# Two-layer block: hybrid attention-convolution mixer, state-space mixer, modulated norms and gated FFNs

A Trainium2 kernel in Tile, and a series of changes to it. Each change is traced through the code, then its result is given.

The kernel runs `mixer0`, `ffn(0)`, `mixer1` and `ffn(1)` over 512 latent and 256 context tokens of width 1024. Operands are split into a high and a low part, and `mm3` adds three products in PSUM. Weights come in by DMA through the four-slot `raw` ring, are split by ScalarE and VectorE, and land in rings cut from two large SBUF tiles, `arena_r` (`R`) and `arena_f` (`F`). These rings are plain column ranges, reused in the order in which the code is traced: dependency tracking orders overlapping accesses by that order, so a slot reused too soon in the code gives wrong data rather than a stall. Most row sums for the norms come from ScalarE squares with `accum_out`; the squares themselves go to `junk`, which in the printed lines serves only as their output.

## The inputs

The reference program's inputs, by name, type and shape:

~~~text
x: float32 [1, 512, 1024]
c: float32 [1, 1024]
ctx: float32 [1, 256, 1024]
c_ctx: float32 [1024]
mod_w: float32 [2, 1024, 6144]
mod_b: float32 [2, 6144]
norm_w: float32 [2, 4, 1024]
ffn_w_up: float32 [2, 1024, 5632]
ffn_conv_w: float32 [2, 3, 5632]
ffn_w_down: float32 [2, 2816, 1024]
hyb_w_in: float32 [1, 1024, 2208]
mla_q_norm: float32 [1, 384]
mla_kv_norm: float32 [1, 256]
mla_w_uq: float32 [1, 384, 768]
mla_w_ukv: float32 [1, 256, 1024]
sconv_w: float32 [1, 3, 512]
hyb_w_out: float32 [1, 1024, 1024]
ssd_w_in: float32 [1, 1024, 5184]
ssd_conv_w: float32 [1, 3, 3072]
ssd_conv_b: float32 [1, 3072]
ssd_a_log: float32 [1, 2, 32]
ssd_dt_bias: float32 [1, 2, 32]
ssd_d: float32 [1, 32]
ssd_norm: float32 [1, 2048]
ssd_w_out: float32 [1, 2048, 1024]
~~~

## The kernel

This version passes the check below. Parts that the changes do not touch are left out, as marked.

~~~python
from contextlib import ExitStack
import numpy as np
import concourse.bass as bass
import concourse.tile as tile
from concourse import mybir
F32 = mybir.dt.float32
F32R = mybir.dt.float32r
BF16 = mybir.dt.bfloat16
AF = mybir.ActivationFunctionType
ALU = mybir.AluOpType
AX = mybir.AxisListType
D = 1024
NL = 512
NC = 256
NT = NL + NC
DFF = 2816
NPAIR = DFF // 128
EPS = 1e-6
KB = 256
SCALE = float((64 + 32) ** -0.5)
LAT, CTX = (0, NL), (NL, NT)
SEGS = (LAT, CTX)
class Ring:
    def __init__(self, arena, offs, size):
        self.a, self.offs, self.size, self.i = arena, list(offs), size, 0
    def __call__(self, n=None):
        o = self.offs[self.i % len(self.offs)]
        self.i += 1
        n = self.size if n is None else n
        assert n <= self.size, (n, self.size)
        return self.a[:, o:o + n]
def ring(arena, off, size, n):
    return Ring(arena, [off + j * size for j in range(n)], size)
class Bump:
    def __init__(self, arena, off, end):
        self.a, self.o, self.end = arena, off, end
    def __call__(self, n):
        o = self.o
        self.o += n
        assert self.o <= self.end, (self.o, self.end)
        return self.a[:, o:o + n]
    def ring(self, size, n):
        o = self.o
        self.o += size * n
        assert self.o <= self.end, (self.o, self.end)
        return ring(self.a, o, size, n)
class HT:
    def __init__(self, arena, nk, lat, ctx=None):
        self.t = {}
        for k in range(nk):
            for i in range(2):
                if lat is not None:
                    o = lat + (2 * k + i) * NL
                    self.t[i, k, 0] = arena[:, o:o + NL]
                if ctx is not None:
                    o = ctx + (2 * k + i) * NC
                    self.t[i, k, 1] = arena[:, o:o + NC]
    def __call__(self, i, k, c0, c1):
        if c0 < NL:
            return self.t[i, k, 0][:, c0:c1]
        return self.t[i, k, 1][:, c0 - NL:c1 - NL]
class HT2(HT):
    def __init__(self, tiles):
        self.tiles = tiles
    def __call__(self, i, k, c0, c1):
        return self.tiles[i][k][:, c0:c1]
class Kern:
    def __init__(self, tc, io, out, stop=None, taps=None):
        self.tc, self.nc, self.io, self.out, self.stop, self.dbg = tc, tc.nc, io, out, stop, taps or {}
        self.fill = None
    def act(self, out, in_, func=AF.Identity, **kw):
        self.nc.scalar.activation(out=out, in_=in_, func=func, **kw)
    def ts(self, out, in0, s1, op0=ALU.mult, s2=None, op1=None, eng=None):
        kw = dict(out=out, in0=in0, scalar1=s1, scalar2=s2, op0=op0)
        if op1 is not None:
            kw["op1"] = op1
        (eng or self.nc.vector).tensor_scalar(**kw)
    def stt(self, out, in0, s, in1, op0, op1):
        self.nc.vector.scalar_tensor_tensor(out=out, in0=in0, scalar=s, in1=in1, op0=op0, op1=op1)
    def tt(self, out, a, b, op, eng=None):
        (eng or self.nc.vector).tensor_tensor(out=out, in0=a, in1=b, op=op)
    def dma(self, out, in_):
        self.nc.sync.dma_start(out=out, in_=in_)
    def banks(self, p, t):
        self.P = Ring(self.psa, [512 * j for j in p], 1024)
        self.T = Ring(self.psa, [512 * j for j in t], 512)
    def mm(self, out, a, b, start, stop):
        self.nc.tensor.matmul(out, a, b, start=start, stop=stop)
    def mm3(self, out, a, b, start, stop):
        self.mm(out, a[0], b[0], start, False)
        self.mm(out, a[0], b[1], False, False)
        self.mm(out, a[1], b[0], False, stop)
    def tr(self, out, in_):
        self.nc.tensor.transpose(out, in_, self.ident)
    def split(self, src, hi, lo):
        self.act(hi, src, AF.Copy)
        self.tt(lo, src, hi, ALU.subtract)
    def load(self, src, n, **rr):
        r = self.raw(n)
        self.dma(r.rearrange(**rr) if rr else r, src)
        return r
    def loadw(self, src, n, rg, pat=None, **dims):
        r = self.raw(n)
        self.dma(r.rearrange(pat, **dims) if pat else r, src)
        hl = rg(2 * n)
        self.split(r, hl[:, :n], hl[:, n:])
        return hl[:, :n], hl[:, n:]
    def small(self, n):
        t = self.smallr[self.si % len(self.smallr)]
        self.si += 1
        return t[:, :n]
    def rstd(self, ss, n):
        g = self.nc.gpsimd
        w = ss.shape[1]
        r = self.small(w)
        self.ts(r, ss, 1.0 / n, ALU.mult, EPS, ALU.add, eng=g)
        self.tt(r, r, self.mh[:, :w], ALU.pow, eng=g)
        return r
    def sumsq(self, x):
        ss = self.small(1)
        self.act(self.junk[:, :x.shape[1]], x, AF.Square, accum_out=ss)
        return ss
    def tap(self, name, ap, where=None):
        if name in self.dbg:
            d = self.dbg[name]
            self.dma(d if where is None else d[where], ap if ap.dtype == F32 else ap.bitcast(F32))
    def build(self):
        tc = self.tc
        with ExitStack() as ctx:
            pool = ctx.enter_context(tc.tile_pool(name="sb", bufs=1))
            psum = ctx.enter_context(tc.tile_pool(name="ps", bufs=1, space=bass.MemoryType.PSUM))
            self.psa = psum.tile([128, 4096], F32, name="psum")
            self.banks((0, 2, 4), (6, 7))
            dram = ctx.enter_context(tc.tile_pool(name="dr", bufs=1, space=bass.MemoryType.DRAM))
            self.NR, self.NF = 124 * KB, 81 * KB + 192
            self.R = pool.tile([128, self.NR], F32R, name="arena_r")
            self.F = pool.tile([128, self.NF], F32, name="arena_f")
            self.junk = pool.tile([128, 1024], BF16, name="junk")
            self.xd = dram.tile([NT, D], F32, name="x_dram")
            self.ad = dram.tile([32, 1024], F32, name="a_dram")
            self.yd = dram.tile([2 * D, NL], F32, name="y_dram")
            b = Bump(self.F, 0, self.NF)
            cst = self.cst = b(664)
            self.ident, self.ones, self.sel, self.triF, self.triB = (cst[:, j * 128:(j + 1) * 128] for j in range(5))
            self.mh = cst[:, 640:664]
            colp = b(64)
            self.colA = {(n, c): colp[:, (n * 2 + c) * 16:(n * 2 + c) * 16 + 8] for n in range(2) for c in range(2)}
            self.colB = {(n, c): colp[:, (n * 2 + c) * 16 + 8:(n * 2 + c) * 16 + 16] for n in range(2) for c in range(2)}
            self.scc = b(16)
            self.modb = b(96)
            self.nwc = b(32)
            self.fcw = b(264)
            self.qkvw = b(5)
            self.scw = b(12)
            self.gcol = b(3)
            self.ss6 = b(6)
            self.keep = b(8)
            self.smallr = [b(6) for _ in range(24)]
            self.si = 0
            self.macc = b.ring(1024, 2)
            self.gwr = b.ring(1024, 2)
            self.raw = b.ring(1024, 4)
            self.fb = b.o
            self.res = {}
            self.mixer0()
            if self.stop == "mix0":
                return
            self.ffn(0)
            if self.stop == "ffn0":
                return
            self.mixer1()
            if self.stop == "mix1":
                return
            self.ffn(1)
    def mod_step(self, acc, r, c, k):
        s = self.scc[:, c * 8 + k:c * 8 + k + 1]
        if k == 0:
            self.ts(acc, r, s)
        else:
            self.stt(acc, r, s, acc, ALU.mult, ALU.add)
    def mod_cols(self, parts, l, j, c):
        ps = self.T()
        for f in range(8):
            for i, (acc, sel) in enumerate(parts):
                self.mm(ps[:, f:f + 1], acc[:, f * 128:(f + 1) * 128], sel, i == 0, i == len(parts) - 1)
        self.mod_fin(ps[:, :8], l, j, c)
    def mod_fin(self, ps, l, j, c):
        n = j // 3
        b = self.modb[:, l * 48 + j * 8:l * 48 + j * 8 + 8]
        if j % 3 == 0:
            self.tt(self.colB[n, c], ps, b, ALU.add)
        else:
            t = self.colA[n, c]
            self.tt(t, ps, b, ALU.add)
            self.stt(t, t, 1.0, self.nwc[:, l * 16 + n * 8:l * 16 + n * 8 + 8], ALU.add, ALU.mult)
    def mod_g(self, acc, l, j):
        ps = self.P()
        for h in range(2):
            self.mm(ps[:, h * 512:(h + 1) * 512], self.ones, acc[:, h * 512:(h + 1) * 512], True, True)
        b = self.raw()
        self.dma(b, self.io["mod_b"][l:l + 1, j * D:(j + 1) * D].to_broadcast([128, D]))
# ... lines 202 to 222 left out
    def set_fill(self, chunks):
        def gen():
            for l, j, conds in chunks:
                yield from self.mod_chunk(l, j, conds)
        self.drain()
        self.fill = gen()
    def pump(self, n=1):
        for _ in range(n):
            if self.fill is None:
                return
            try:
                next(self.fill)
            except StopIteration:
                self.fill = None
    def drain(self):
        while self.fill is not None:
            self.pump()
    def norm_tok(self, xn, x):
        r = self.rstd(self.sumsq(x), D)
        self.ts(xn, x, r)
    def to_hT(self, xns, hT, c0, n, c, tmp, par=0):
        A, B = self.colA[n, c], self.colB[n, c]
        w = 128 * len(xns)
        for f in range(8):
            ps = self.T(w)
# ... lines 248 to 255 left out
    def gemm_fm(self, ps, w, hT, nk=8, segs=SEGS):
        for c0, c1 in segs:
            for k in range(nk):
                self.mm3(ps[:, c0:c1], [w[i][:, k * 128:(k + 1) * 128] for i in range(2)],
                         [hT(i, k, c0, c1) for i in range(2)], k == 0, k == nk - 1)
    def taps(self, y, u, wc, segs):
        for c0, c1 in segs:
            self.stt(y[:, c0 + 1:c1], u[:, c0:c1 - 1], wc[:, 0:1], y[:, c0 + 1:c1], ALU.mult, ALU.add)
            self.stt(y[:, c0:c1 - 1], u[:, c0 + 1:c1], wc[:, 2:3], y[:, c0:c1 - 1], ALU.mult, ALU.add)
    def mixer0(self):
# ... lines 266 to 271 left out
        G = [b(512) for _ in range(3)]
# ... lines 273 to 282 left out
        O32 = b.ring(256, 2)
        hT = HT(R, 8, 0, 32 * KB)
        wb = 48 * KB
        W = ring(R, wb, 2048, 3)
        cb = 72 * KB
        b = Bump(R, cb, 124 * KB)
        cnb = [b(2 * NT) for _ in range(5)]
        cn = [[t[:, i * NT:(i + 1) * NT] for t in cnb] for i in range(2)]
        cq, ck = HT2([cn[i][0:3] for i in range(2)]), HT2([cn[i][3:5] for i in range(2)])
        kpb = b.o
        Kp = [[b(NT) for i in range(2)] for e in range(2)]
        rest = b.o
        WK = b.ring(512, 2)
        mixb = [R[:, o:o + 2 * NT] for o in (wb + 1536, wb + 1536 + 2 * NT, wb + 1536 + 4 * NT, b.o)]
        b(2 * NT)
        WQ = ring(R, wb, 768, 2)
        mixA = [[t[:, i * NT:(i + 1) * NT] for t in mixb] for i in range(2)]
        V = [R[:, t * 1024:(t + 1) * 1024] for t in range(6)]
        Q = ring(R, 6144, 2 * NT, 2)
        PT = ring(R, 6144 + 4 * NT, 1024, 3)
        dma(self.scc, io["cc"])
        dma(self.cst, io["cst"])
        xsrc = [io["x"][t * 128:(t + 1) * 128, :] for t in range(4)] + \
               [io["ctx"][t * 128:(t + 1) * 128, :] for t in range(2)]
        self.act(self.scc, self.scc, AF.Silu)
        scb = tmp(512), tmp(512)
        for k in range(8):
            for c in range(2):
                self.act(scb[k // 4][:, (k % 4) * 128 + c * 64:(k % 4) * 128 + (c + 1) * 64], self.ones[:, :64], AF.Copy,
                         scale=self.scc[:, c * 8 + k:c * 8 + k + 1])
        cw = []
        xq = [0]
        def next_x():
            t = xq[0]
            xq[0] += 1
            dma(xs[t], xsrc[t])
            self.norm_tok(xs[t], xs[t])
        xl = F[:, fb:fb + 4096].rearrange("p (t f) -> p t f", t=4)
        for j in (1, 0):
# ... lines 322 to 343 left out
            for f in range(8):
                self.mm(pc[:, 2 * f:2 * f + 2], row[:, f * 128:(f + 1) * 128], sel, True, True)
            pc = pc.rearrange("p (f c) -> p c f", c=2)
            for c in range(2):
                self.mod_fin(pc[:, c, :], 0, j, c)
        WX = Ring(R, [kpb, kpb + 2048, wb], 2048)
        W.i = 1
        with self.tc.issue_after(md.ins):
            cw = [self.loadw(io["hyb_w"][j], 1024, WX) for j in range(3)]
            for _ in range(2):
                next_x()
        A, B = self.colA[0, 0], self.colB[0, 0]
# ... lines 356 to 391 left out
        def rows(g, n):
            ps = self.T()
            for t in range(6):
                self.mm(ps[:, t:t + 1], sqs[g][:, t * 128:(t + 1) * 128], self.ones[:, 0:1], True, True)
            ss = self.small(6)
            self.act(ss, ps[:, :6], AF.Copy)
            return self.rstd(ss, n)
        def rbc(r):
            ps = self.P(NT)
            dg = tmp()
            for t in range(6):
                self.ts(dg[:, t * 128:(t + 1) * 128], self.ident, r[:, t:t + 1])
                self.mm(ps[:, t * 128:(t + 1) * 128], self.ones, dg[:, t * 128:(t + 1) * 128], True, True)
            return ps
        def proj(j):
            w = self.loadw(io["hyb_w"][j], 1024, W)
            ps = self.P(NT)
            self.gemm_fm(ps, w, hT)
            return ps
# ... lines 411 to 426 left out
        for c0, c1 in SEGS:
            self.mm(pk[:, c0:c1], self.sel, t[:, c0:c1], True, True)
        for e in range(2):
            sl = slice(64, 128) if e == 0 else slice(0, 64)
# ... lines 431 to 438 left out
            gc = tmp()
            self.act(gc, ps, AF.Copy)
            self.pump(2)
            ps = proj(7 + 3 * j)
            u = tmp()
            self.tt(u, ps, gc, ALU.mult)
            y = conv32[j]
            wc = self.scw[:, 3 * j:3 * j + 3]
            self.act(y, u, scale=wc[:, 1:2])
            self.taps(y, u, wc, SEGS)
            self.pump(2)
            ps = proj(8 + 3 * j)
            self.tt(y, ps, y, ALU.mult)
            self.pump(3)
        self.drain()
        psa = self.psa
        PS, PQ, PO, PTp = Ring(psa, [0], 1536), Ring(psa, [1536], NT), Ring(psa, [2560], 512), Ring(psa, [3072, 3584], 512)
        wv = self.loadw(io["uv"], 1024, ring(R, wb, 2048, 1))
        pv = Ring(psa, [0, 512, 1024, 1536], 512)
        for t in range(6):
            ps = pv()
            for k in range(2):
                self.mm3(ps, [ck(i, k, t * 128, (t + 1) * 128) for i in range(2)],
                         [wv[i][:, k * 512:(k + 1) * 512] for i in range(2)], k == 0, k == 1)
            v4 = V[t].rearrange("p (h i d) -> p h i d", h=8, i=2)
            p3 = ps.rearrange("p (h d) -> p h d", h=8)
            self.act(v4[:, :, 0, :], p3, AF.Copy)
            self.tt(v4[:, :, 1, :], p3, v4[:, :, 0, :], ALU.subtract)
        def key_proj(p):
            w = self.loadw(io["uk"][p], 256, WK)
            ps = PQ()
            self.gemm_fm(ps, w, ck, nk=2)
            k32 = K32()
            self.act(k32, ps, AF.Copy)
            return k32
        def key_rows(k32, e):
            sl = slice(0, 64) if e == 0 else slice(64, 128)
            self.act(Kp[e][0][sl], k32[sl], AF.Copy)
            self.tt(Kp[e][1][sl], k32[sl], Kp[e][0][sl], ALU.subtract, eng=nc.gpsimd)
        def q_head(h):
            w = self.loadw(io["uq"][h], 384, WQ)
            ps = PQ()
            self.gemm_fm(ps, w, cq, nk=3)
            q32 = Q32()
            self.tt(q32, ps, Geff[h % 2], ALU.mult)
            q = Q()
            self.act(q[:, :NT], q32, AF.Copy)
            self.tt(q[:, NT:], q32, q[:, :NT], ALU.subtract, eng=nc.gpsimd)
            return q[:, :NT], q[:, NT:]
        def scores(h, part, q):
# ... lines 489 to 491 left out
            for i in range(2):
                t = 2 * part + i
                a = [q[j][:, t * 128:(t + 1) * 128] for j in range(2)]
                for c0, c1 in (SEGS if i == 0 else SEGS[::-1]) if part < 2 else (CTX,):
                    o = i * n + (c0 - (NT - n) if i == 0 or part == 2 else (c0 - NL if c0 else NC))
                    self.mm3(ps[:, o:o + c1 - c0], a, [kp[j][:, c0:c1] for j in range(2)], True, True)
            nm, sm, ri = self.small(2), self.small(2), self.small(2)
            nc.vector.tensor_reduce(out=nm, in_=ps.rearrange("p (i n) -> p i n", i=2), axis=AX.X, op=ALU.max, negate=True)
            p = Pr(2 * n)
            for i in range(2):
                self.act(p[:, i * n:(i + 1) * n], ps[:, i * n:(i + 1) * n], AF.Exp, bias=nm[:, i:i + 1],
                         accum_out=sm[:, i:i + 1])
            nc.vector.reciprocal(ri, sm)
            for i in range(2):
                self.ts(p[:, i * n:(i + 1) * n], p[:, i * n:(i + 1) * n], ri[:, i:i + 1])
            return p
        def values(h, part, p):
            n = NT if part < 2 else NC
            po = PO(256)
            kts = range(6) if part < 2 else (4, 5)
            def col(i, kt):
                if part == 2:
                    return i * n + (kt - 4) * 128
                return i * n + (kt * 128 if i == 0 else ((kt - 4) * 128 if kt >= 4 else NC + kt * 128))
            for kk in range(0, len(kts), 2):
                pt = PTp()
                for k in range(2):
# ... lines 519 to 525 left out
                for k in range(2):
                    kt = kts[kk + k]
                    v = V[kt][:, h * 128:(h + 1) * 128]
                    self.mm(po, v, hi[:, k * 256:(k + 1) * 256], kt == kts[0], False)
                    self.mm(po, v, lo[:, k * 256:(k + 1) * 256], False, kt == kts[-1])
            t = O32()
            sl = slice(0, 64) if h % 2 == 0 else slice(64, 128)
            self.act(t[0:64], po[64:128], AF.Copy)
            self.tt(m32[sl, part * 256:(part + 1) * 256], po[0:64], t[0:64], ALU.add)
        k32 = key_proj(0)
        qs = {0: q_head(0)}
# ... lines 537 to 540 left out
        for u, (h, part) in enumerate(units):
            if part == 0 and h + 1 < 8:
                qs[h + 1] = q_head(h + 1)
            if part == 1 and h % 2 == 1 and h < 7:
                k32 = key_proj((h + 1) // 2)
                key_rows(k32, 0)
            if u + 1 < len(units):
                prob[u + 1] = scores(*units[u + 1], qs[units[u + 1][0]])
            if part == 1 and h % 2 == 1 and h < 7:
                key_rows(k32, 1)
            values(h, part, prob.pop(u))
            if part == 2 and h % 2 == 1:
                self.split(m32, mixA[0][h // 2], mixA[1][h // 2])
                self.tap("attn", m32, h // 2)
        for j in range(4):
            self.tap("conv", conv32[j], j)
        b = Bump(R, cb, kpb)
        mixC = [[None] * 4, [None] * 4]
        for j in range(4):
            for i in range(2):
                mixC[i][j] = b(NT)
            self.split(conv32[j], mixC[0][j], mixC[1][j])
        cend = b.o
        mix = HT2([mixC[i] + mixA[i] for i in range(2)])
        wo0 = Ring(R, [k * 1024 for k in range(8)], 1024)
        wo1 = Ring(R, [32 * KB + k * 1024 for k in range(4)] + [kpb, cend, rest, wb], 1024)
        b = Bump(F, fb, self.NF)
        xn = [b(1024) for _ in range(6)]
        m0 = [b(512) for _ in range(6)]
        dr = b.ring(1024, 1)
        order = [4, 5, 6, 7, 0, 1, 2, 3]
        def wo_half(hf, rg):
            ws = []
            for kk in range(0, 8, 2):
                r = self.raw()
                r3 = r.rearrange("p (k c) -> p k c", k=2)
                src = io["hyb_o"][order[kk] * 128:(order[kk] + 2) * 128, hf * 512:(hf + 1) * 512]
                dma(r3, src.rearrange("(k p) c -> p k c", p=128))
                for k in range(2):
                    hl = rg()
                    self.split(r[:, k * 512:(k + 1) * 512], hl[:, :512], hl[:, 512:])
                    ws.append((hl[:, :512], hl[:, 512:]))
            return ws
        WO = Ring(psa, [512 * j for j in range(6)], 512)
        def wo_tile(t, ws):
            ps = WO()
            for k in range(8):
                self.mm3(ps, [mix(i, k, t * 128, (t + 1) * 128) for i in range(2)], ws[k], k == 0, k == 7)
            return ps
        w0 = wo_half(0, wo0)
        ss0 = [self.ss6[:, t:t + 1] for t in range(6)]
        for t in range(6):
            ps = wo_tile(t, w0)
            self.act(self.junk[:, :512], ps, AF.Square, accum_out=ss0[t])
            self.act(m0[t], ps, AF.Copy)
        w1 = wo_half(1, wo1)
        hT2 = HT(R, 8, 0, 32 * KB)
        tm2 = ring(F, dr.offs[0], 512, 2)
        for t in range(6):
            c = 0 if t < 4 else 1
            ps = wo_tile(t, w1)
            dma(xn[t], xsrc[t])
            self.finish_mixer(t, c, 0, [(m0[t], ss0[t]), (ps, self.sumsq(ps))], xn[t], dr())
            self.norm_tok(xn[t], xn[t])
            if t == 3:
                self.to_hT(xn[:4], hT2, 0, 1, 0, tm2)
        self.hT = hT2
        self.rest_hT = lambda: self.to_hT(xn[4:], hT2, NL, 1, 1, tm2, par=1)
        self.upw = [kpb + 1024, wb, wb + 2048]
        self.set_fill([(0, 5, (0, 1)), (1, 1, (0, 1)), (1, 0, (0, 1)), (1, 4, (0,)), (1, 3, (0,))])
    def finish_mixer(self, t, c, l, halves, x, d, pre=None):
        g = self.nc.gpsimd
        ss = self.small(1)
        self.tt(ss, halves[0][1], halves[1][1], ALU.add, eng=g)
        if pre is not None:
            self.tt(ss, ss, pre, ALU.mult, eng=g)
            self.tt(ss, ss, pre, ALU.mult, eng=g)
        r = self.rstd(ss, D)
        if pre is not None:
            self.tt(r, r, pre, ALU.mult, eng=g)
        g = self.res[l, 2, c]
        for hf in range(2):
            s = slice(hf * 512, (hf + 1) * 512)
            self.stt(d[:, s], halves[hf][0], r, g[:, s], ALU.mult, ALU.mult)
        self.tt(x, x, d, ALU.add)
        self.dma(self.xd[t * 128:(t + 1) * 128, :], x)
        self.tap("x%d" % l, x, slice(t * 128, (t + 1) * 128))
    def ffn(self, l):
        io, R, F, fb = self.io, self.R, self.F, self.fb
        last = l == 1
        ntt = 4 if last else 6
        segs = SEGS[:1] if last else SEGS
        n = NL if last else NT
        hT = self.hT
        W = Ring(R, self.upw, 2048)
        b = Bump(R, 0 if last else 64 * KB, self.NR)
        gt = [b(2 * NT) for _ in range(4)]
        wd = Ring(R, [24 * KB, 32 * KB, 40 * KB] if last else [88 * KB, 96 * KB, 114 * KB], 2048)
        b = Bump(F, fb, self.NF)
        macc = [b(1024) for _ in range(6)]
        tmp = b.ring(NT, 4)
        xr = b.ring(1024, 2)
        groups, p = [], 0
        for g in (2, 2, 3, 3, 3, 3, 3, 3):
            groups.append(list(range(p, p + g)))
            p += g
        head = {}
        parts = ((0, 256), (256, 512)) if last else SEGS
        for j in (0, NPAIR, 1):
            head[j] = self.loadw(io["ffn_up"][l * 44 + j], 1024, W), self.P(n)
            self.gemm_fm(head[j][1], head[j][0], hT, segs=parts[:1])
        self.rest_hT()
        for j in (0, NPAIR, 1):
# ... lines 654 to 668 left out
        def pair(p):
            ya = up(p)
            yg = up(NPAIR + p)
            self.act(ya, ya, AF.Silu)
            self.tt(ya, ya, yg, ALU.mult)
            g = gt[p % 4]
            self.split(ya, g[:, :n], g[:, NT:NT + n])
        def down_w(p):
            wds[p] = self.loadw(io["ffn_down"][l, p * 128:(p + 1) * 128, :], 1024, wd)
        def down(gi):
            grp = groups[gi]
            for t in range(ntt):
# ... lines 681 to 689 left out
                else:
                    self.tt(macc[t], ps, macc[t], ALU.add)
                if gi == len(groups) - 1:
                    finish(t)
                    if not last and t == 3:
                        self.to_hT(macc[:4], hT, 0, 0, 0, tmp)
        def finish(t):
# ... lines 697 to 703 left out
            self.tap("xf%d" % l, m, slice(t * 128, (t + 1) * 128))
            if last:
                self.dma(self.out[t * 128:(t + 1) * 128, :], m)
            else:
# ... lines 708 to 710 left out
        for p in groups[0]:
            pair(p)
            down_w(p)
        for gi in range(len(groups)):
            nxt = groups[gi + 1] if gi + 1 < len(groups) else []
            for p in nxt[:1]:
                pair(p)
            if not nxt:
                self.drain()
            down(gi)
            for p in nxt:
                if p != nxt[0]:
                    pair(p)
                down_w(p)
        self.rest_hT = lambda: self.to_hT(macc[4:], hT, NL, 0, 1, tmp, par=1)
    def mixer1(self):
        nc, io, R, F, fb = self.nc, self.io, self.R, self.F, self.fb
        dma, pool = self.dma, self.nc.gpsimd
        def v3(a, m):
            return a.rearrange("p (m d) -> p m d", m=m)
        hT = self.hT
        b = Bump(R, 48 * KB, self.NR)
        W = b.ring(2048, 3)
        XHL = b.ring(2048, 2)
        Ch = [b(NL) for _ in range(2)]
        Bt = [b(NT) for _ in range(2)]
        Mr = b.ring(1024, 2)
        Sr = b.ring(1024, 2)
        XW = b.ring(1024, 2)
        b = Bump(F, fb, fb + 5888)
        wst, etot = b(384), b(384)
        exA, bias = b(256), b(256)
        o = b.o
        dtt = [b(384) for _ in range(6)]
        b.o = o
        Rt = b.ring(1024, 3)
        S32 = b(512)
# ... lines 748 to 757 left out
        CB = [b(512) for _ in range(2)]
        ybuf = [b(1024) for _ in range(2)]
        alog, dtb, dsk = b(64), b(64), b(32)
        scol = b(112)
        ssz = b(32)
        dtB = v3(b(128), 4)
        t512 = Ring(F, [t0, t0 + 512, b.o], 512)
        b(512)
        cbd, coef = [b(4) for _ in range(2)], [b(16) for _ in range(2)]
# ... lines 767 to 771 left out
        def bc_in(a, m, d):
            return a.rearrange("p (m o) -> p m o", o=1).to_broadcast([128, m, d])
        def bc_out(a, m, d):
            return a.rearrange("p (o d) -> p o d", o=1).to_broadcast([128, m, d])
# ... lines 776 to 778 left out
        def dt_gemm(segs):
            for c0, c1 in segs:
                for k in range(8):
                    self.mm3(pdt[:64, c0:c1], [wdt[i][:, k * 64:(k + 1) * 64] for i in range(2)],
                             [hT(i, k, c0, c1) for i in range(2)], k == 0, k == 7)
# ... lines 784 to 818 left out
        A = e
# ... lines 820 to 844 left out
            def __init__(self, load, pieces):
                self.load, self.pieces, self.w, self.early = load, pieces, None, True
        def feat_job(j, key, fm, segs=SEGS):
            n = segs[-1][1]
            st = {}
            def piece(i):
                def run(w):
                    if i == 0:
                        st["ps"] = self.P(n)
                    self.gemm_fm(st["ps"], w, hT, segs=segs[i:i + 1])
                    if i == len(segs) - 1:
                        pend[key] = feat_conv(j, st["ps"], fm, segs)
                return run
            return Job(lambda: self.loadw(io["ssd_w"][j], 1024, W), [piece(i) for i in range(len(segs))])
        def feat_conv(j, ps, fm, segs):
            wc = cw[:, 3 * j:3 * j + 3]
            t = fm(segs[-1][1])
            self.act(t, ps, scale=wc[:, 1:2], bias=cbias[:, j:j + 1])
            self.taps(t, ps, wc, segs)
            return t
        def gate_job(hg):
            def load():
                return [self.loadw(io["ssd_z"][hg, :, kk * 1024:(kk + 1) * 1024], 1024, W) for kk in range(2)]
            key = "z%d" % hg
            def piece(t):
                def run(ws):
                    if t == 0:
                        pend[key] = self.P()
                    for k in range(8):
                        self.mm3(pend[key][:, t * 256:(t + 1) * 256], [hT(i, k, t * 128, (t + 1) * 128) for i in range(2)],
                                 [ws[k // 4][i][:, (k % 4) * 256:(k % 4 + 1) * 256] for i in range(2)], k == 0, k == 7)
                return run
            return Job(load, [piece(t) for t in range(4)])
        x3 = v3(x32, 6)
        def x_tok(ts):
            for j, t in enumerate(ts):
                s = slice(j * 128, (j + 1) * 128)
                for c0, n in ((4, 2), (0, 4)):
                    pt = self.T(n * 128)
                    for c in range(n):
                        self.tr(pt[:, c * 128:(c + 1) * 128], t[:, (c0 + c) * 128:(c0 + c + 1) * 128])
                    self.act(x3[:, c0:c0 + n, s], v3(pt, n), AF.Copy)
        def xs_split():
            xl = XHL().rearrange("p (m i d) -> p m i d", i=2, d=64)
            xv = v3(x32[:, :1024], 16)
            self.act(xl[:, :, 0, :], xv, AF.Copy)
            self.tt(xl[:, :, 1, :], xv, xl[:, :, 0, :], ALU.subtract)
            return xl
# ... lines 893 to 912 left out
        def scan(hg):
# ... lines 914 to 927 left out
            def upd(d, ps, c, first=None):
                S = S32[:, d * 256:(d + 1) * 256]
                o = c * 64 + d * 32 + hg * 4
                src = S if first is None else first
                self.tt(v3(S, 4), v3(src, 4), bc_in(etot[:, o:o + 4], 4, 64), ALU.mult,
                        eng=pool if first is None else None)
                self.tt(S, S, ps, ALU.add)
            def yoff(j):
# ... lines 936 to 939 left out
                for d, c in ((0, j), (1, 3 - j)):
                    self.mm3(po[:, d * 256:(d + 1) * 256], [Ch[i][:, c * 128:(c + 1) * 128] for i in range(2)],
                             [sp[:, i * 512 + d * 256:i * 512 + (d + 1) * 256] for i in range(2)], True, True)
                t = t512()
                for d, c in ((0, j), (1, 3 - j)):
                    o = c * 64 + d * 32 + hg * 4
                    self.tt(v3(t[:, d * 256:(d + 1) * 256], 4), v3(po[:, d * 256:(d + 1) * 256], 4),
                            bc_in(exA[:, o:o + 4], 4, 64), ALU.mult)
                    ys = y[:, c * 256:(c + 1) * 256]
# ... lines 949 to 981 left out
        def diag(hg, c, xl, m):
# ... lines 983 to 989 left out
            pd = self.T(512)
            for h in range(4):
                o = pd[:, h * 128:(h + 1) * 128]
                xx = xl[:, c * 4 + h, :, :]
                self.mm(o, mhl[:, h * 128:(h + 1) * 128], xx, True, False)
                self.mm(o, mhl[:, 512 + h * 128:512 + (h + 1) * 128], xx, False, True)
            p4 = pd.rearrange("p (h i d) -> p h i d", h=4, i=2)
            yv = v3(y[:, c * 256:(c + 1) * 256], 4)
            for i in range(2):
                self.tt(yv, p4[:, :, i, :], yv, ALU.add)
            yield
        def finish(hg, z):
            y = ybuf[hg % 2]
            self.tt(z, z, y, ALU.mult)
            for t in range(4):
                self.act(self.junk[:, :256], z[:, t * 256:(t + 1) * 256], AF.Square,
                         accum_out=ssz[:, t * 8 + hg:t * 8 + hg + 1])
            for jj in range(2):
                pt = self.T(512)
                for t in range(4):
                    self.tr(pt[:, t * 128:(t + 1) * 128], z[:, t * 256 + jj * 128:t * 256 + (jj + 1) * 128])
                o = t512()
                f = hg * 2 + jj
                self.act(o, pt, scale=snorm[:, f:f + 1])
                dma(self.yd[f * 128:(f + 1) * 128, :], o)
        yk = [R[:, o:o + 1024] for o in [k * 1024 for k in range(12)] + [72 * KB + k * 1024 for k in range(4)]]
        def yk_load(k):
            r = self.raw()
            dma(v3(r, 2), self.yd[k * 128:(k + 2) * 128, :].rearrange("(k p) c -> p k c", p=128))
            for i in range(2):
                self.split(r[:, i * 512:(i + 1) * 512], yk[k + i][:, :512], yk[k + i][:, 512:])
        def wo(hf, kk):
            src = io["ssd_o"][kk * 128:(kk + 2) * 128, hf * 512:(hf + 1) * 512]
            return self.loadw(src.rearrange("(k p) c -> p k c", p=128), 1024, W, "p (k c) -> p k c", k=2)
        def acc(ps, toks, w, kk):
            for i, t in enumerate(toks):
                for k in range(2):
                    self.mm3(ps[i], [yk[kk + k][:, j * 512 + t * 128:j * 512 + (t + 1) * 128] for j in range(2)],
                             [w[j][:, k * 512:(k + 1) * 512] for j in range(2)], kk + k == 0, kk + k == 15)
        po = []
        def out_job(kk):
            def load():
                yk_load(kk)
                return wo(0, kk)
            def piece(tp):
                def run(w):
                    if not po:
                        pp = [self.P(), self.P()]
                        po.extend(pp[t // 2][:, (t % 2) * 512:(t % 2 + 1) * 512] for t in range(4))
                    acc(po[2 * tp:2 * tp + 2], (2 * tp, 2 * tp + 1), w, kk)
                return run
            return Job(load, [piece(0), piece(1)])
        rounds = []
        for hg in range(-1, 8):
            js = []
            if hg + 2 < 8:
                js += [feat_job(2 * hg + 4 + q, "x%d" % q, fmx) for q in range(2)]
            if hg >= 0 and hg % 2 == 0 and hg + 2 < 8:
                g = hg // 2 + 1
                js += [feat_job(16 + g, "b", fmb), feat_job(20 + g, "c", fmc, SEGS[:1])]
            if 0 <= hg < 7:
                js.append(gate_job(hg))
            if hg == 6:
                js.append(gate_job(7))
            if hg == 7:
                js += [out_job(kk) for kk in range(0, 12, 2)]
            rounds.append(js)
        rounds[7][0].early = rounds[7][1].early = rounds[8][0].early = False
        queue = [j for js in rounds for j in js]
        todo = []
        def fetch(i):
            if i < len(queue) and queue[i].w is None:
                queue[i].w = queue[i].load()
        def fill(n=1):
            for _ in range(n):
                if todo:
                    i, p = todo.pop(0)
                    fetch(i)
                    queue[i].pieces[p](queue[i].w)
                    if p == len(queue[i].pieces) - 1 or (i + 1 < len(queue) and queue[i + 1].early):
                        fetch(i + 1)
        for j in (0, 1):
            pend["x%d" % j] = feat_conv(j, heads[j][1], fmx, SEGS)
# ... lines 1073 to 1080 left out
        for hg in range(-1, 8):
            js = rounds[hg + 1]
            todo.extend((qi + i, p) for i, j in enumerate(js) for p in range(len(j.pieces)))
            qi += len(js)
            n0 = len(todo)
            slots = [0, 14]
            def room():
                slots[0] += 1
                want = -(-n0 * slots[0] // slots[1])
                fill(max(0, want - (n0 - len(todo))))
            xt = [pend.pop("x%d" % q) for q in range(2) if "x%d" % q in pend]
            bc = [pend.pop(k) for k in "bc" if k in pend]
            for t in xt + bc:
                self.act(t, t, AF.Silu)
            zt = []
            for i, h in enumerate(zpend):
                z = zs if i == 0 else zs2
                self.act(z, pend.pop("z%d" % h), AF.Silu)
                zt.append((h, z))
            zpend = [h for h in range(8) if h == hg or (hg == 6 and h == 7)] if 0 <= hg < 7 else []
            if hg == 7:
# ... lines 1102 to 1117 left out
            for q in range(4):
                next(sc, None)
                if hg >= 0:
                    dg = diag(hg, q, xl, ms[q])
                    if q + 2 < 4:
                        ms.append(decay(hg, q + 2))
                    next(dg)
                room()
                next(sc, None)
                room()
                if hg >= 0:
                    next(dg)
            fill(len(todo))
            xl = xln
        finish(7, z7)
# ... lines 1133 to 1140 left out
        ssy = self.ss6[:, :4]
        nc.vector.tensor_reduce(out=ssy, in_=v3(ssz, 4), axis=AX.X, op=ALU.add)
        ry = self.keep[:, 0:4]
        self.ts(ry, ssy, 1.0 / 2048, ALU.mult, EPS, ALU.add, eng=pool)
        self.tt(ry, ry, self.mh[:, :4], ALU.pow, eng=pool)
        ss0 = self.keep[:, 4:8]
        yk_load(12)
        acc(po, range(4), wo(0, 12), 12)
        p = self.P()
        p1 = [p[:, i * 512:(i + 1) * 512] for i in range(2)]
        for kk in range(0, 14, 2):
            if kk == 4:
                yk_load(14)
            acc(p1, (0, 1), wo(1, kk), kk)
            self.pump(1)
        acc(po, range(4), wo(0, 14), 14)
        for t in range(4):
            self.act(self.junk[:, :512], po[t], AF.Square, accum_out=ss0[:, t:t + 1])
            self.act(m0[t], po[t], AF.Copy)
        self.drain()
        self.set_fill([(1, 5, (0,))])
        self.hT = HT(R, 8, 88 * KB)
        for tp in range(2):
            toks = (2 * tp, 2 * tp + 1)
            if tp == 0:
                ps = p1
                acc(ps, toks, wo(1, 14), 14)
            else:
                p = self.P()
                ps = [p[:, i * 512:(i + 1) * 512] for i in range(2)]
                for kk in range(0, 16, 2):
                    acc(ps, toks, wo(1, kk), kk)
            for i, t in enumerate(toks):
                dma(xn[t], self.xd[t * 128:(t + 1) * 128, :])
                self.finish_mixer(t, 0, 1, [(m0[t], ss0[:, t:t + 1]), (ps[i], self.sumsq(ps[i]))], xn[t], dr(),
                                  ry[:, t:t + 1])
                self.norm_tok(xn[t], xn[t])
# ... lines 1178 to 1181 left out
def _pack(w):
    k, m = w.shape
    return np.ascontiguousarray(w.reshape(k // 128, 128, m // 128, 128).transpose(2, 1, 0, 3)).reshape(m // 128, 128, k)
def layout(inp):
# ... lines 1186 to 1240 left out
    C, S = np.concatenate([co, co]), np.concatenate([-si, si])
    one, zero = np.ones((32, NL), np.float32), np.zeros((32, NL), np.float32)
    ge = np.concatenate([one, one, C, S]) * np.float32(SCALE)
    go = np.concatenate([C, S, one, one]) * np.float32(SCALE)
    a["G"] = np.concatenate([ge, go, np.concatenate([C, C, S, S])], 1).astype(np.float32)
    o1, z1 = np.ones((32, 1)), np.zeros((32, 1))
    a["gcol"] = np.concatenate([np.concatenate([o1, o1, o1, z1]) * SCALE, np.concatenate([o1, z1, o1, o1]) * SCALE,
                                np.concatenate([o1, o1, z1, z1])], 1).astype(np.float32)
    return {k: np.ascontiguousarray(v) for k, v in a.items()}
def kernel(**inputs):
    from concourse import bacc
    from concourse.bass_utils import run_bass_kernel_spmd as _run
    arrs = layout(inputs)
    nc = bacc.Bacc("TRN2", target_bir_lowering=False, num_devices=1)
    io = {n: nc.dram_tensor("in_%s_dram" % n, a.shape, F32, kind="ExternalInput").ap() for n, a in arrs.items()}
    out = nc.dram_tensor("out_0_dram", (NL, D), F32, kind="ExternalOutput").ap()
    with tile.TileContext(nc) as tc:
        Kern(tc, io, out).build()
    nc.compile()
    r = _run(nc, [{"in_%s_dram" % n: a for n, a in arrs.items()}], core_ids=[0])
    return r.results[0]["out_0_dram"].reshape(1, NL, D)
~~~

## The check

Each version is built for the chip and then run in the instruction-level simulator with its race detector on. The run must end, and the outputs must be finite and agree with the reference within bounds. A version can fail by a data race (a PSUM bank conflict among them), a semaphore race, a deadlock, NaN or inf, wrong values, a read of memory that it has not written, or a refusal by the build. The simulator fills memory that was never written with NaN and refuses most reads of bytes that still belong to an earlier tile. Tile gives a tile its slot at its first write; tiles of one tag take their slots in the order in which the code first writes them, while other ready work may be reordered; a deadlock over slots is found when the kernel is built.

## Change 1, to the kernel above

~~~diff
--- before.py
+++ after.py
@@ -1054,7 +1054,7 @@
             if hg == 7:
                 js += [out_job(kk) for kk in range(0, 12, 2)]
             rounds.append(js)
-        rounds[7][0].early = rounds[7][1].early = rounds[8][0].early = False
+        rounds[7][1].early = rounds[8][0].early = False
         queue = [j for js in rounds for j in js]
         todo = []
         def fetch(i):
~~~

The change leaves `rounds[7][0]`, the job from `gate_job(6)`, with `early` at True, so `fill` may load its weights after any piece of the job before it. Two things are to be checked: whether the three slots of `W` hold both loads of `gate_job(6)` beside the two that `gate_job(5)` still reads, and whether the `raw` slots those loads take are already split.

`W = b.ring(2048, 3)` gives three slots in rotation. In round `hg == 5` the last feature job takes one, call it slot 0. `gate_job(5)` then calls `loadw` twice, so `ws[0]` lies in slot 1 and `ws[1]` in slot 2. Each of its four pieces runs `k` from 0 to 7 and reads `ws[k // 4]`, so both slots are needed until piece 3. After piece 0, `queue[i + 1].early` is True and `fetch(i + 1)` runs the two loads of `gate_job(6)`, which take slots 0 and 1. Slot 1 is overwritten with three pieces still to come.

Each `loadw` takes one of four `raw` slots and issues its own `self.split(r, hl[:, :n], hl[:, n:])` before it returns. Earlier loads are therefore split in code order, and a reusing DMA waits for those reads. That place holds.

The overwrite is ordered, so there is no race: pieces 1 to 3 read the new bytes. For `k` 0 to 3 they use group 6's second half, and `z5` is wrong.

Verdict: it gives wrong values.

Result: the version gave wrong values.

~~~text
output 0 (1, 512, 1024): relative error 1.233e-01 (under 2e-2 is asked for); farthest at (0, 440, 344): -4.99802303314209 for -1.3295058012008667
~~~

## Change 2, to the kernel above

This one passes the check and is taken as given; a later change starts from it.

~~~diff
--- before.py
+++ after.py
@@ -118,8 +118,21 @@
         return r
     def sumsq(self, x):
         ss = self.small(1)
-        self.act(self.junk[:, :x.shape[1]], x, AF.Square, accum_out=ss)
+        self.square_sum(x, ss)
         return ss
+    def sinks(self, *aps):
+        self.sk = {n: [self.junk[:, j:j + n] for j in range(0, 1024, n)] for n in (256, 512, 1024)}
+        for a in aps:
+            self.sk[1024].append(a)
+            if len(a.shape) == 2:
+                for n in (256, 512):
+                    self.sk[n] += [a[:, j:j + n] for j in range(0, 1024, n)]
+    def square_sum(self, x, ss):
+        sk = self.sk[x.shape[1]]
+        sk.append(sk.pop(0))
+        if len(sk[-1].shape) == 3:
+            x = x.rearrange("p (m d) -> p m d", m=2)
+        self.act(sk[-1], x, AF.Square, accum_out=ss)
     def tap(self, name, ap, where=None):
         if name in self.dbg:
             d = self.dbg[name]
@@ -162,6 +175,7 @@
             self.raw = b.ring(1024, 4)
             self.fb = b.o
             self.res = {}
+            self.sinks()
             self.mixer0()
             if self.stop == "mix0":
                 return
@@ -300,6 +314,7 @@
         V = [R[:, t * 1024:(t + 1) * 1024] for t in range(6)]
         Q = ring(R, 6144, 2 * NT, 2)
         PT = ring(R, 6144 + 4 * NT, 1024, 3)
+        self.sinks(R[:, kpb + 4096:kpb + 5120])
         dma(self.scc, io["cc"])
         dma(self.cst, io["cst"])
         xsrc = [io["x"][t * 128:(t + 1) * 128, :] for t in range(4)] + \
@@ -451,6 +466,7 @@
             self.tt(y, ps, y, ALU.mult)
             self.pump(3)
         self.drain()
+        self.sinks()
         psa = self.psa
         PS, PQ, PO, PTp = Ring(psa, [0], 1536), Ring(psa, [1536], NT), Ring(psa, [2560], 512), Ring(psa, [3072, 3584], 512)
         wv = self.loadw(io["uv"], 1024, ring(R, wb, 2048, 1))
@@ -568,6 +584,7 @@
         xn = [b(1024) for _ in range(6)]
         m0 = [b(512) for _ in range(6)]
         dr = b.ring(1024, 1)
+        self.sinks(b(1024))
         order = [4, 5, 6, 7, 0, 1, 2, 3]
         def wo_half(hf, rg):
             ws = []
@@ -729,6 +746,7 @@
         def v3(a, m):
             return a.rearrange("p (m d) -> p m d", m=m)
         hT = self.hT
+        self.sinks()
         b = Bump(R, 48 * KB, self.NR)
         W = b.ring(2048, 3)
         XHL = b.ring(2048, 2)
@@ -1002,8 +1020,7 @@
             y = ybuf[hg % 2]
             self.tt(z, z, y, ALU.mult)
             for t in range(4):
-                self.act(self.junk[:, :256], z[:, t * 256:(t + 1) * 256], AF.Square,
-                         accum_out=ssz[:, t * 8 + hg:t * 8 + hg + 1])
+                self.square_sum(z[:, t * 256:(t + 1) * 256], ssz[:, t * 8 + hg:t * 8 + hg + 1])
             for jj in range(2):
                 pt = self.T(512)
                 for t in range(4):
@@ -1155,7 +1172,7 @@
             self.pump(1)
         acc(po, range(4), wo(0, 14), 14)
         for t in range(4):
-            self.act(self.junk[:, :512], po[t], AF.Square, accum_out=ss0[:, t:t + 1])
+            self.square_sum(po[t], ss0[:, t:t + 1])
             self.act(m0[t], po[t], AF.Copy)
         self.drain()
         self.set_fill([(1, 5, (0,))])
@@ -1254,7 +1271,7 @@
     nc = bacc.Bacc("TRN2", target_bir_lowering=False, num_devices=1)
     io = {n: nc.dram_tensor("in_%s_dram" % n, a.shape, F32, kind="ExternalInput").ap() for n, a in arrs.items()}
     out = nc.dram_tensor("out_0_dram", (NL, D), F32, kind="ExternalOutput").ap()
-    with tile.TileContext(nc) as tc:
+    with tile.TileContext(nc, schedule_with_timeline_sim=True) as tc:
         Kern(tc, io, out).build()
     nc.compile()
     r = _run(nc, [{"in_%s_dram" % n: a for n, a in arrs.items()}], core_ids=[0])
~~~

## Change 3, to the kernel above

~~~diff
--- before.py
+++ after.py
@@ -118,8 +118,12 @@
         return r
     def sumsq(self, x):
         ss = self.small(1)
-        self.act(self.junk[:, :x.shape[1]], x, AF.Square, accum_out=ss)
+        self.square_sum(x, ss)
         return ss
+    def square_sum(self, x, ss):
+        i = self.nc.scalar.activation(out=self.junk[:, :x.shape[1]], in_=x, func=AF.Square, accum_out=ss).ins
+        self.tc.declare_no_dep(i, group="junk", query=mybir.DependencyQuery.ANY, reason="squares are not read")
+        self.tc.add_to_no_dep_group("junk", i)
     def tap(self, name, ap, where=None):
         if name in self.dbg:
             d = self.dbg[name]
~~~

The change sends `sumsq` through `square_sum`, which puts each square in the no-dependency group "junk" and declares it free of dependencies within that group. Two things are to be checked: whether unordered writes of `junk` by these squares and by the direct `self.act` squares are race-free, and whether each `accum_out` into a `smallr` slot stays ordered against that slot's other accesses.

`norm_tok(xs[t], xs[t])` hands `square_sum` a 1024-column tile, so each of these squares writes all of `junk`. In two successive `next_x()` calls the second square reads another `xs[t]`, filled by its own DMA, and puts its sum in another `smallr` slot; `junk` is the only memory the two share. Both are in group "junk", so that write-after-write edge is gone and no wait replaces it. The Trainium skill's page "ScalarE: Activation LUTs" states that back-to-back ACTIVATEs overlap by about 93 ns, so issue order alone does not finish the first write. The direct `self.act` squares keep their edges, but none is traced between these two squares. The two writes race.

In `norm_tok`, `ss` is read on GpSimd by `self.ts(r, ss, 1.0 / n, ALU.mult, EPS, ALU.add, eng=g)`, which is outside the group. That read waits for the square, and the slot's next writer, 24 `small` calls later, waits for the read. The sums stay ordered.

Every printed use of `junk` is a Square's output, so a chip would lose no value; only the race rule is broken.

Verdict: it fails with a data race.

Result: the version failed with a data race.

~~~text
RaceCondition: Single-core race (core 0)
WRITE(junk_66) without proper synchronization with prior op WRITE(junk_66) which is Activation instruction #18, but this WRITE is only synchronized with Activation instructions through #1.
Prior Instruction I-96 : ACT Activation wait:S[DMAHW4_49]>=16 out=[dt.bfloat16@junk_66_set:[[1024, 128], [1, 1024]], dt.float32@arena_f_65_set+1170:[[20928, 128], [1, 1]]] in=[dt.float32@arena_f_65_set+9506:[[20928, 128], [1, 1024]], 0, 1, 0] func=ActivationFunctionType.Square  update:S[Activation_49]++1
Current Instruction I-107 : ACT Activation wait:S[DMAHW7_49]>=16 out=[dt.bfloat16@junk_66_set:[[1024, 128], [1, 1024]], dt.float32@arena_f_65_set+1182:[[20928, 128], [1, 1]]] in=[dt.float32@arena_f_65_set+10530:[[20928, 128], [1, 1024]], 0, 1, 0] func=ActivationFunctionType.Square  update:S[Activation_49]++1
~~~

## Change 4, on top of change 2

This one passes the check and is taken as given; later changes start from it.

~~~diff
--- before.py
+++ after.py
@@ -314,7 +314,6 @@
         V = [R[:, t * 1024:(t + 1) * 1024] for t in range(6)]
         Q = ring(R, 6144, 2 * NT, 2)
         PT = ring(R, 6144 + 4 * NT, 1024, 3)
-        self.sinks(R[:, kpb + 4096:kpb + 5120])
         dma(self.scc, io["cc"])
         dma(self.cst, io["cst"])
         xsrc = [io["x"][t * 128:(t + 1) * 128, :] for t in range(4)] + \
@@ -608,7 +607,7 @@
         ss0 = [self.ss6[:, t:t + 1] for t in range(6)]
         for t in range(6):
             ps = wo_tile(t, w0)
-            self.act(self.junk[:, :512], ps, AF.Square, accum_out=ss0[t])
+            self.square_sum(ps, ss0[t])
             self.act(m0[t], ps, AF.Copy)
         w1 = wo_half(1, wo1)
         hT2 = HT(R, 8, 0, 32 * KB)
@@ -650,9 +649,13 @@
         n = NL if last else NT
         hT = self.hT
         W = Ring(R, self.upw, 2048)
+        if last:
+            self.sinks(*[R[:, o * KB:o * KB + 1024] for o in (48, 52)])
+        else:
+            self.sinks(R[:, 104 * KB:124 * KB].rearrange("p (m d) -> p m d", m=2)[:, :, :512])
         b = Bump(R, 0 if last else 64 * KB, self.NR)
         gt = [b(2 * NT) for _ in range(4)]
-        wd = Ring(R, [24 * KB, 32 * KB, 40 * KB] if last else [88 * KB, 96 * KB, 114 * KB], 2048)
+        wd = Ring(R, [24 * KB, 32 * KB, 40 * KB] if last else [88 * KB, 96 * KB, 116 * KB], 2048)
         b = Bump(F, fb, self.NF)
         macc = [b(1024) for _ in range(6)]
         tmp = b.ring(NT, 4)
~~~

## Change 5, on top of change 4

~~~diff
--- before.py
+++ after.py
@@ -314,6 +314,7 @@
         V = [R[:, t * 1024:(t + 1) * 1024] for t in range(6)]
         Q = ring(R, 6144, 2 * NT, 2)
         PT = ring(R, 6144 + 4 * NT, 1024, 3)
+        self.sinks(R[:, kpb + 4096:kpb + 5120])
         dma(self.scc, io["cc"])
         dma(self.cst, io["cst"])
         xsrc = [io["x"][t * 128:(t + 1) * 128, :] for t in range(4)] + \
@@ -1175,7 +1176,7 @@
             self.pump(1)
         acc(po, range(4), wo(0, 14), 14)
         for t in range(4):
-            self.square_sum(po[t], ss0[:, t:t + 1])
+            self.act(self.junk[:, :512], po[t], AF.Square, accum_out=ss0[:, t:t + 1])
             self.act(m0[t], po[t], AF.Copy)
         self.drain()
         self.set_fill([(1, 5, (0,))])
@@ -1274,7 +1275,7 @@
     nc = bacc.Bacc("TRN2", target_bir_lowering=False, num_devices=1)
     io = {n: nc.dram_tensor("in_%s_dram" % n, a.shape, F32, kind="ExternalInput").ap() for n, a in arrs.items()}
     out = nc.dram_tensor("out_0_dram", (NL, D), F32, kind="ExternalOutput").ap()
-    with tile.TileContext(nc, schedule_with_timeline_sim=True) as tc:
+    with tile.TileContext(nc) as tc:
         Kern(tc, io, out).build()
     nc.compile()
     r = _run(nc, [{"in_%s_dram" % n: a for n, a in arrs.items()}], core_ids=[0])
~~~

The change restores the `R` sink in `mixer0`, sends the `po` squares of `mixer1` back to `junk[:, :512]`, and drops `schedule_with_timeline_sim=True`. Two things are to be checked: whether `R[:, kpb + 4096:kpb + 5120]` holds nothing live while squares may land there, and whether the default schedule keeps every sink write ordered against the other users of its columns.

`b = Bump(R, cb, 124 * KB)` starts at column 18432. Five `cnb` buffers of 1536 end at `kpb`, 26112; `Kp` ends at `rest`, 29184; `WK` ends at 30208; the last `mixb` buffer runs from there to 31744, the end of `R`. The sink is 30208 to 31232, inside that buffer, and the second `WX` slot, from `kpb + 2048`, ends exactly at 30208. The buffer gets its values from `self.split(m32, mixA[0][h // 2], mixA[1][h // 2])` at `h` 7, traced after `self.drain()` and the `self.sinks()` that leaves only `junk` slices. No square lands on live data.

Sinks are slices of the tiles `junk`, `R` and `F`, so each write enters their access history while the code is traced, before any scheduling. The default schedule may move ready work, but it keeps those edges and emits the waits. The four `po` squares overlap only in `junk[:, :512]`, which chains them, and each sums into its own column of `ss0`. After `mixer1`'s `self.sinks()` the 512-wide sinks are two halves of the same tile, so a later square that overlaps `junk[:, :512]` is ordered behind them too, and one in the other half needs no order.

Verdict: it passes the check.

Result: the version passed the check.

## Change 6, on top of change 4

~~~diff
--- before.py
+++ after.py
@@ -314,6 +314,7 @@
         V = [R[:, t * 1024:(t + 1) * 1024] for t in range(6)]
         Q = ring(R, 6144, 2 * NT, 2)
         PT = ring(R, 6144 + 4 * NT, 1024, 3)
+        self.sinks(R[:, kpb + 4096:kpb + 5120])
         dma(self.scc, io["cc"])
         dma(self.cst, io["cst"])
         xsrc = [io["x"][t * 128:(t + 1) * 128, :] for t in range(4)] + \
@@ -1023,7 +1024,8 @@
             y = ybuf[hg % 2]
             self.tt(z, z, y, ALU.mult)
             for t in range(4):
-                self.square_sum(z[:, t * 256:(t + 1) * 256], ssz[:, t * 8 + hg:t * 8 + hg + 1])
+                self.act(self.junk[:, :256], z[:, t * 256:(t + 1) * 256], AF.Square,
+                         accum_out=ssz[:, t * 8 + hg:t * 8 + hg + 1])
             for jj in range(2):
                 pt = self.T(512)
                 for t in range(4):
~~~

The change restores the `R` sink in `mixer0` and writes the squares of `finish` in `mixer1` straight to `junk[:, :256]`. Two things are to be checked: whether `R[:, kpb + 4096:kpb + 5120]` stays clear of `WX` and of the last `mixb` buffer's live data, and whether the repeated writes of `junk[:, :256]` stay ordered while each `ssz` column keeps its own sum.

`WX = Ring(R, [kpb, kpb + 2048, wb], 2048)` has slots at 26112 to 28160, 28160 to 30208 and 12288 to 14336, with `kpb` at 26112. The sink starts at `kpb + 4096`, which is 30208, the first column past the second slot. It covers the first 1024 of the 1536 columns of the last `mixb` buffer. That buffer is `mixA[0][3]` and `mixA[1][3]`, filled by `self.split` at `h` 7. By then `self.sinks()` after `self.drain()` has left only `junk` slices, and the overlapping write is ordered behind the earlier squares. Both stay clear.

In `finish` every square now writes `junk[:, :256]` through `self.act`, with the normal dependency tracking of the tile. Each write is chained to the one before it, which can cost overlap but leaves no unordered pair. The sums go to column `t * 8 + hg`; `t` 0 to 3 and `hg` 0 to 7 give 32 distinct columns, the whole of `ssz = b(32)`. The `tensor_reduce` over `v3(ssz, 4)` is traced after `finish(7, z7)`, waits for those writes and adds eight columns per token tile.

Verdict: it passes the check.

Result: the version passed the check.

## Change 7, on top of change 4

~~~diff
--- before.py
+++ after.py
@@ -314,6 +314,7 @@
         V = [R[:, t * 1024:(t + 1) * 1024] for t in range(6)]
         Q = ring(R, 6144, 2 * NT, 2)
         PT = ring(R, 6144 + 4 * NT, 1024, 3)
+        self.sinks(R[:, kpb + 4096:kpb + 5120])
         dma(self.scc, io["cc"])
         dma(self.cst, io["cst"])
         xsrc = [io["x"][t * 128:(t + 1) * 128, :] for t in range(4)] + \
~~~

The change restores the sink `R[:, kpb + 4096:kpb + 5120]` for the first part of `mixer0`. Two things are to be checked: whether those columns lie outside `WX` and everything else live in `R` until the `self.sinks()` after `drain`, and whether the last `mixb` buffer, which covers them, is written only after the final square that lands there.

The map of `R` in `mixer0` puts `hT` at 0 to 12288, `W` at 12288 to 18432, `cnb` up to 26112, `Kp` up to 29184, `WK` up to 30208 and the last `mixb` buffer at 30208 to 31744. `WX` reuses 26112 to 30208 and 12288 to 14336. The sink `R[:, kpb + 4096:kpb + 5120]` is 30208 to 31232, so it meets only the last `mixb` buffer. Nothing else in that map shares a column with it.

`sinks` builds Python lists while the code is traced. Until `self.drain()`, `self.sk[1024]` holds `junk` and the new slice, and `sk.append(sk.pop(0))` alternates them. The `self.sinks()` after `drain` replaces the lists with `junk` slices, so every square sent to this slice is traced before it. The buffer's writer, `self.split(m32, mixA[0][h // 2], mixA[1][h // 2])` at `h` 7, is traced later, and overlapping columns of one tile put it behind those squares. Its values survive until `wo_tile` reads them. `self.sinks(b(1024))` and the calls in `ffn` and `mixer1` rebuild the lists again, so no later rotation changes.

Verdict: it passes the check.

Result: the version passed the check.
